# A change to a kernel

A Trainium2 kernel in raw Bass. Each change is traced through the code before it is run; then its result is given, and at the end why.

## The inputs

From the reference program:

~~~python
D_MODEL = 1024
BATCH = 1
SEQ = 512
DEPTH = 1
DEC_BATCH = 8
DEC_SEQ = 1
PAST_LEN = 4096
PAGE_SIZE = 128
A_HEADS = 8
A_HEAD_DIM = 64
A_WIDTH = A_HEADS * A_HEAD_DIM
DECAY_RANK = 64
ICLR_RANK = 64
GATE_RANK = 128
GN_EPS = 64e-5
B_HEADS = 8
B_HEAD_DIM = 64
B_WIDTH = B_HEADS * B_HEAD_DIM
Q_BLOCK = 128
SHIFT_COLS = 3 * A_WIDTH + DECAY_RANK + ICLR_RANK + GATE_RANK
FOX_COLS = 3 * B_WIDTH + B_HEADS
GATE_COLS = 2 * D_MODEL
IN_COLS = SHIFT_COLS + FOX_COLS + GATE_COLS
A_SPLITS = [A_WIDTH, 2 * A_WIDTH, 3 * A_WIDTH, 3 * A_WIDTH + DECAY_RANK, 3 * A_WIDTH + DECAY_RANK + ICLR_RANK]
PEER_HEADS = 8
PEER_N_KEYS = 128
PEER_N_EXPERTS = PEER_N_KEYS * PEER_N_KEYS
PEER_TOPK = 16
PEER_QDIM = 256
PEER_HALF = PEER_QDIM // 2
PEER_BLOCK = 128
DN_ALPHA = (2.0 * DEPTH) ** 0.25
DN_BETA = (8.0 * DEPTH) ** -0.25
LN_EPS = 1e-5
kernel_name = 'rwkv7_fox_peer_hybrid_step'
~~~

The reference program's inputs, by name, type and shape:

~~~text
x_prompt: float32 [1, 512, 1024]
x_sample: float32 [8, 1, 1024]
cache_k: float32 [1, 320, 128, 8, 64]
cache_v: float32 [1, 320, 128, 8, 64]
cache_logf: float32 [1, 320, 128, 8]
state_wkv: float32 [1, 8, 8, 64, 64]
state_shift: float32 [1, 8, 1792]
page_table: int32 [8, 32]
c_prompt: float32 [1, 1024]
c_sample: float32 [8, 1024]
w_ada: float32 [1, 1024, 6144]
b_ada: float32 [1, 6144]
w_in: float32 [1, 1024, 5384]
mu_shift: float32 [1, 1792]
w0: float32 [1, 512]
w2_decay: float32 [1, 64, 512]
a0: float32 [1, 512]
a2_iclr: float32 [1, 64, 512]
g2_gate: float32 [1, 128, 512]
k_k: float32 [1, 512]
k_a: float32 [1, 512]
r_k: float32 [1, 8, 64]
ln_x_w: float32 [1, 512]
ln_x_b: float32 [1, 512]
b_forget: float32 [1, 8]
w_up_a: float32 [1, 512, 1024]
w_up_b: float32 [1, 512, 1024]
w_o: float32 [1, 1024, 1024]
ln1_g: float32 [1, 1024]
ln1_b: float32 [1, 1024]
peer_wq: float32 [1, 1024, 2048]
peer_keys1: float32 [1, 128, 128]
peer_keys2: float32 [1, 128, 128]
peer_u: float32 [1, 16384, 1024]
peer_v: float32 [1, 16384, 1024]
ln2_g: float32 [1, 1024]
ln2_b: float32 [1, 1024]
~~~

## The kernel

This version passes the check below. Parts that the changes do not touch are left out, as marked.

~~~python
from contextlib import ExitStack
from itertools import chain
import numpy as np
import concourse.bass as bass
from concourse import mybir
P = 128
D = 1024
KD = D // P
T = 512
NT = T // P
NS = 8
TT = T + NS
H = 8
HD = 64
W = H * HD
NC = W // P
# ... lines 17 to 26 left out
C = 64
# ... lines 28 to 30 left out
PH = 8
KEYS = 128
TOP = 16
SLOTS = PH * TOP
BLOCK = P // TOP
HEADS = NT * PH
# ... lines 37 to 41 left out
DECAY = float(np.exp(-0.5))
SCALE = HD ** -0.5
NEG = -1.0e30
LOW = -3.0e38
CONST = {}
_at = 0
# ... lines 48 to 53 stand in the diff
CONST_COLS = _at
CONST_B = CONST["causal"][0]
CONST_C = CONST["gmask"][0]
CONST_D = CONST["part"][0]
PAR = {}
_at = 0
for _name, _n in [("mu_shift", MS), ("w0", NC), ("a0", NC), ("k_k", NC), ("k_a", NC), ("r_k", NC),
                  ("ln_x_w", NC), ("ln_x_b", NC), ("b_ada", 16)]:
    PAR[_name] = (_at, _n)
    _at += _n
PAR_ROWS = _at
def constants():
    c = np.zeros((P, CONST_COLS), np.float32)
    p = np.arange(P)
    def put(name, value):
        at, n = CONST[name]
        c[:value.shape[0], at:at + n] = value
    put("ident", np.eye(P))
    put("headones", (p[:, None] // HD == p[None, :] // HD) * 1.0)
    put("ones", np.ones((P, P)))
    put("causal", np.where(p[None, :] <= p[:, None], 0.0, NEG))
    s, t = (p % C)[:, None], np.arange(C)[None, :]
    put("gmask", np.concatenate([s < t, s <= t], 1) * 1.0)
    put("suffix", ((p[:, None] // PAGES == p[None, :] // PAGES) & (p[:, None] > p[None, :])) * 1.0)
# ... lines 78 to 80 left out
        lv.append((s // (2 * b) == t // (2 * b)) & (s % (2 * b) < b) & (t % (2 * b) >= b))
    put("levels", np.concatenate(lv, 1) * 1.0)
    put("reset", np.broadcast_to((np.arange(T) % C != 0) * 1.0, (P, T)))
    rows = np.zeros((NS + 1, NS + 1, P))
# ... lines 85 to 90 stand in the diff
    put("part", (part[:, None] == np.arange(BLOCK)[None, :]) * 1.0)
    put("half", (part[:, None] == np.arange(BLOCK)[None, :]) * 0.5)
    put("block", (block[:, None] == np.arange(TOP)[None, :]) * 1.0)
    put("place", ((32 * block + p % 32)[:, None] == np.arange(TOP * 32)[None, :]) * 1.0)
    put("iota", np.broadcast_to(np.arange(TOP) * 1.0, (P, TOP)))
    return c
(LOAD, PROJ, FOX, SAMPLE, PRE, CHAIN, NORM, LATE) = range(8)
GROUPS = ((0, 2 * P), (2 * P, 2 * P + NS))
# ... lines 99 to 101 left out
def place_buffers(buffers, limit):
    best = None
    for seed in range(3000):
        spread = np.random.RandomState(seed).uniform(0.0, 1.0, (2, len(buffers)))
# ... lines 106 to 117 left out
            top = max(top, at + n)
        if top <= limit:
            return placed
        best = min(best or top, top)
# ... lines 122 to 128 stand in the diff
    ("logf_rows", 2 * D, LOAD, LOAD), ("prefix", 2 * D, LOAD, LOAD), ("page_tot", 64, LOAD, LOAD),
    ("ada_t", 16 * 9, LOAD, PROJ), ("ada_rows", 2 * P, LOAD, LOAD), ("h_t", KD * TT, LOAD, FOX), ("gate_rows", 2 * T, FOX, SAMPLE), ("gate_s", 16 * NS, FOX, SAMPLE), ("w_f", KD * H, LOAD, PROJ),
    ("hs_pad", KD * 32, LOAD, FOX), ("srow", 2 * P, PROJ, FOX),
    ("wring0", 4096, LOAD, PRE), ("wring1", 4096, LOAD, PRE), ("wlate0", 2048, CHAIN, LATE), ("wlate1", 2048, CHAIN, LATE),
    ("mix", MS * TT, PROJ, NORM), ("prev", MS * TT, PROJ, PROJ), ("z9", MS * 9, PROJ, FOX),
    ("shift_out", 512, FOX, SAMPLE),
    ("q_t", NC * T, PROJ, FOX), ("k_t", NC * T, PROJ, FOX), ("v_rows", NT * W, PROJ, FOX),
    ("k_rows", W, FOX, SAMPLE), ("f", TT, PROJ, SAMPLE), ("f2", TT, PROJ, FOX), ("logf_out", NT * H, PROJ, SAMPLE),
    ("qs", W, PROJ, SAMPLE), ("ks", W, PROJ, SAMPLE), ("vs", W, PROJ, CHAIN), ("bf", 16, LOAD, PROJ),
    ("qb", NS * W, PROJ, SAMPLE), ("pages", RING * W, PROJ, CHAIN), ("scores", H * 256, PROJ, CHAIN),
    ("bias", H * 256, LOAD, SAMPLE), ("small", 585, SAMPLE, SAMPLE), ("pn_rows", NS * H, SAMPLE, CHAIN),
    ("probs", 3 * T, FOX, FOX), ("probs_t", 2 * T, FOX, FOX), ("rowstat", 3 * NT * H, FOX, FOX),
    ("b_out", NC * TT, FOX, LATE),
    ("lora", 512 * 2, LOAD, PRE),
    ("bk", NC * NCH * P, PRE, CHAIN), ("rk", NC * NCH * P, PRE, CHAIN), ("kk", NC * TT, SAMPLE, PRE),
    ("sig", NC * TT, SAMPLE, PRE), ("iclr", NC * TT, SAMPLE, PRE), ("t1", NC * TT, SAMPLE, PRE),
    ("svec", 6 * NC * NS, PRE, PRE), ("shead", 6 * HD, PRE, CHAIN),
    ("wkv", 2048, PRE, CHAIN), ("wkv_tmp", 2048, CHAIN, CHAIN), ("gate", NC * TT, SAMPLE, NORM), ("lam", NC * NCH, PRE, CHAIN),
    ("so_rows", W, CHAIN, CHAIN), ("vm", 2 * W, CHAIN, CHAIN),
    ("g", 2 * H * P, CHAIN, CHAIN), ("bkn", 2 * NC * P, CHAIN, CHAIN), ("uv", 3 * W, CHAIN, CHAIN),
    ("inv", 2 * NC * C, CHAIN, CHAIN), ("inv_t", 2 * NC * C, CHAIN, CHAIN), ("y", 2 * NC * C, CHAIN, CHAIN),
    ("xt", 2 * NC * C, CHAIN, CHAIN), ("r_sb", NC * C, CHAIN, CHAIN), ("state", NC * C, CHAIN, CHAIN), ("zeros", NC * C, CHAIN, CHAIN),
    ("o_t", NC * TT, CHAIN, LATE),
    ("n1", NC * TT, NORM, NORM), ("n2", NC * TT, NORM, NORM), ("mixed", KD * SPAN, LATE, LATE), ("sg", 3 * SPAN, NORM, LATE),
    ("x2", D, NORM, LATE), ("bc", 3 * D, NORM, LATE), ("bmod", 2 * 512, SAMPLE, PRE), ("an_rows", 2 * P, SAMPLE, PRE),
    ("ln", 2 * D, NORM, LATE), ("x1", NT * D, LATE, LATE), ("h2", 5 * D, LATE, LATE),
    ("key_t", 2 * P, LATE, LATE), ("key_rows", 2 * P, NORM, LATE),
    ("qp", 4 * SPAN, LATE, LATE), ("score_rows", 512, LATE, LATE), ("ta", 2048, LATE, LATE), ("tb", 2048, LATE, LATE),
    ("idx", 5 * SLOTS, LATE, LATE), ("coef", 5 * SLOTS, LATE, LATE), ("top", 1536, LATE, LATE),
    ("rows", ROW_RING * D, LATE, LATE), ("spread", 2 * TOP * 32, LATE, LATE), ("pick_i", 2 * P, LATE, LATE), ("idx_t", 2 * P, LATE, LATE),
    ("ids_row", NS * PAGES, LOAD, CHAIN), ("ids_col", 2, LOAD, LOAD), ("svalue", 32, PRE, CHAIN),
    ("so_col", 32, CHAIN, CHAIN), ("idx_f", SLOTS, LATE, LATE), ("idx_s", NS, LATE, LATE),
    ("coef_s", NS * NS, LATE, LATE), ("gelu", 448, LATE, LATE),
# ... lines 162 to 190 left out
def psum_jobs():
    jobs = []
    def ring(*names):
        jobs.extend((n, None) for n in names)
    def fixed(bank, name):
        jobs.append((name, bank))
    ring("c_t", "ada0", "par", "ada1", "adat0", "ada2", "adat1", "ada3", "adat2", "adat3")
    ring(*[f"x{t}_{u}" for t in range(NT) for u in range(2)], "xs", "shift_t", "suffix", *[f"bias{u}" for u in range(4)])
    ring("qs", *[f"q{c}" for c in range(NC)], *[f"qb{b}" for b in range(NS)])
    ring("ks", *[f"k{c}" for c in range(NC)], "vs", *[f"v{t}" for t in range(NT)], "f", "fs")
    for m in range(MS):
        if m % 4 == 0:
            ring(f"zs{m // 4}")
        ring(f"z{m}")
        if m in Z_TURN:
            ring(f"zt{m // 4}")
    ring("logf")
    for i in range(NT * H + 3):
        if i < NT * H:
            ring(f"qk{i}")
        if i < 32 and i % 2 == 0:
            ring(f"gc{i // 2}")
        if i < 32 and i % 8 == 1:
            ring(f"gs{i // 8}")
        if i < 32 and i % 8 == 3:
            ring(f"gt{i // 8}")
        if i in ROWS_OUT:
            ring(ROWS_OUT[i])
        if 2 <= i < NT * H + 2:
            ring(f"pt{i - 2}")
        if i >= 3 and (i - 3) % H == 0:
            fixed(6, f"o{(i - 3) // H}")
# ... lines 223 to 229 stand in the diff
    for gp in range(NG):
        for n in (2 * gp, 2 * gp + 1):
            ring(f"bk{n}", f"gm{n}_0", f"gm{n}_1")
        for m in (range(0, 3) if gp == 0 else range(2 * gp + 1, 2 * gp + 3)):
            ring(f"vw{m}")
        if gp in SUMS_AT:
            ring(f"vt{SUMS_AT[gp]}")
        for lv in range(LEVELS):
            ring(f"iy{gp}_{lv}", *([f"inv{gp}_{lv}"] if 0 < lv < LEVELS - 1 else []), *([f"invt{gp}_{lv}"] if lv else []))
        for n in (2 * gp, 2 * gp + 1):
            ring(f"r{n}", f"u{n}", f"oc{n}", f"st{n}")
# ... lines 241 to 247 stand in the diff
        fixed(i % (5 if wide else 2), name)
    for i, name in enumerate(late_jobs(1)):
        fixed(i % 2, name)
    for n in range(HEADS):
# ... lines 252 to 263 left out
    for name, bank in jobs:
# ... lines 265 to 287 left out
def hybrid_step(nc, x_prompt, x_sample, cache_k, cache_v, cache_logf, state_wkv, state_shift, page_table,
# ... lines 289 to 301 left out
    JOB = psum_jobs()
# ... lines 303 to 307 left out
    with ctx:
# ... lines 309 to 311 left out
        def sem(name):
            return ctx.enter_context(nc.semaphore(name))
        def buf(name):
            at, n, _, _ = PLACE[name]
            return arena[:, at:at + n]
        def const(name):
            at, n = CONST[name]
            part, base = (("const", 0) if at < CONST_B else ("const_b", CONST_B) if at < CONST_C else
                          ("const_c", CONST_C) if at < CONST_D else ("const_d", CONST_D))
            return buf(part)[:, at - base:at - base + n]
# ... lines 322 to 324 left out
        eye = const("eye").rearrange("p (b t) -> p b t", b=NS)
        stats = buf("stats")
        par = buf("par")[:, 0:PAR_ROWS]
        par_more = buf("par")[:, PAR_ROWS:PAR_ROWS + 24]
        one_minus_mu, one_minus_ka = par_more[:, 0:MS], par_more[:, MS:MS + NC]
        def param(name, a=0, b=None):
            at, n = PAR[name]
            return par[:, at + a:at + (n if b is None else b)]
# ... lines 333 to 336 left out
        c_t = blocks("c_t", KD)
# ... lines 338 to 351 left out
        kk, sig, iclr, t1, gate = (blocks(x, NC) for x in ("kk", "sig", "iclr", "t1", "gate"))
# ... lines 353 to 355 left out
        svec = buf("svec").rearrange("p (i c b) -> p i c b", i=6, c=NC)
# ... lines 357 to 360 left out
        r_sb, state, o_t = blocks("r_sb", NC), blocks("state", NC), blocks("o_t", NC)
        n1, n2, mixed, sg = blocks("n1", NC), blocks("n2", NC), blocks("mixed", KD), blocks("sg", 3)
# ... lines 363 to 367 left out
        key_t, qp, score_rows = blocks("key_t", 2), buf("qp").rearrange("p (s e n) -> p s e n", s=2, e=2), blocks("score_rows", 2)
        scratch_s = nc.dram_tensor("scratch_scores", (P, 2048), F32, kind="Internal").ap()
        wlate = [buf("wlate0"), buf("wlate1")]
# ... lines 371 to 376 stand in the diff
        bank_full = [sem(f"bank_full{i}") for i in range(8)]
        bank_free = [sem(f"bank_free{i}") for i in range(8)]
        phase_end = sem("phase_end")
        vector_step, scalar_step = sem("vector_step"), sem("scalar_step")
        consts_in, masks_in, x_in, c_in, par_in, shift_in = sem("consts_in"), sem("masks_in"), sem("x_in"), sem("c_in"), sem("par_in"), sem("shift_in")
# ... lines 382 to 427 left out
        dev_squares = sem("dev_squares")
# ... lines 429 to 433 left out
        f_log = sem("f_log")
        shifted = sem("shifted")
        exps_ready = sem("exps_ready")
# ... lines 437 to 443 stand in the diff
        gate_exps = sem("gate_exps")
        gelu_arg = sem("gelu_arg")
        gelu_tanh = sem("gelu_tanh")
# ... lines 447 to 472 left out
        WEIGHTS += [(f"an{j}", [(wada[:, :, 2 * D + 512 * j:2 * D + 512 * (j + 1)], 0, 512)]) for j in range(8)]
# ... lines 474 to 495 left out
        def full(e, job):
            bank, n = JOB[job]
            e.wait_ge(bank_full[bank], n + 1)
        def read(e, job):
            bank, n = JOB[job]
            e.wait_ge(bank_free[bank], n + 1)
        def bank(job):
            return bank_of[JOB[job][0]]
        def make_link(e, step):
            count = [0]
            def link(ins, job=None, signal=None, at=None):
                if job is not None:
                    ins.then_inc(bank_free[JOB[job][0]], 1)
                    e.wait_ge(bank_free[JOB[job][0]], JOB[job][1] + 1)
                elif signal is not None:
                    ins.then_inc(signal, 1)
                    e.wait_ge(signal, at)
                else:
                    count[0] += 1
                    ins.then_inc(step, 1)
                    e.wait_ge(step, count[0])
            def tick(ins):
                count[0] += 1
                ins.then_inc(step, 1)
# ... lines 520 to 533 left out
        def _(sp):
            def load(dst, src, signal):
                sp.dma_start(dst, src).then_inc(signal, 16)
            def store(dst, src):
                sp.dma_start(dst, src).then_inc(stored, 16)
# ... lines 539 to 579 left out
            sp.sem_inc(proj_stored, 1)
# ... lines 581 to 606 left out
            for j in range(8):
                if j == 2:
                    sp.wait_ge(phase_end, 3 * (SAMPLE + 1))
# ... lines 610 to 629 left out
            sp.wait_ge(phase_end, 3 * (PRE + 1))
# ... lines 631 to 637 left out
            sp.sem_inc(wkv_stored, 1)
# ... lines 639 to 642 left out
            sp.sem_inc(wkv_stored, 1)
# ... lines 644 to 663 left out
            sp.wait_ge(phase_end, 3 * (CHAIN + 1))
# ... lines 665 to 729 left out
        def _(pool):
# ... lines 731 to 735 left out
            pool.wait_ge(phase_end, 3 * (LOAD + 1))
# ... lines 737 to 749 left out
            pool.wait_ge(phase_end, 3 * (CHAIN + 1))
# ... lines 751 to 765 left out
        def _(pe):
            mm = nc.tensor.matmul
            def begin(job):
                b, n = JOB[job]
                if n:
                    pe.wait_ge(bank_free[b], n)
                return bank_of[b]
            def end(ins, job):
                ins.then_inc(bank_full[JOB[job][0]], 1)
# ... lines 775 to 797 left out
            def modulations(job, bias=None):
# ... lines 799 to 804 left out
                if bias is not None:
                    scale = bias // 2 == 2
# ... lines 807 to 837 left out
            pe.wait_ge(masks_in, 16)
# ... lines 839 to 895 left out
            for i in range(NT * H + 3):
# ... lines 897 to 936 left out
                if i >= 3:
                    j = i - 3
                    t, h = divmod(j, H)
                    a, c = HD * (h % 2), h // 2
                    if h == 0:
                        o6 = begin(f"o{t}")
                    read(pe, f"pt{j}")
                    ins = product_of(o6[a:a + HD, P * c:P * (c + 1)],
                                  [(v_rows[:, k, HD * h:HD * (h + 1)], probs_t[:, j % 2, P * k:P * (k + 1)])
# ... lines 946 to 949 left out
            def late_modulations(j):
                pe.wait_ge(bmod_in[j % 2], 16 * (j // 2 + 1))
                modulations(f"an{j}", bias=j)
            def head_sums(name, src):
# ... lines 954 to 959 stand in the diff
            pe.wait_ge(snew_ready, 1)
            end(product_of(begin("s_new")[:, 0:64], [(ones[0:8, :], sm(8, 72)[0:8, :])]), "s_new")
            pe.wait_ge(lora_in, 48)
            pe.wait_ge(lora_ready, 2)
            o = begin("lora_s")
            for i in (0, 2):
                w, x = kinds[i]
                for c in range(NC):
                    at = (NC * i + c) * NS
                    ins = mm(o[:, at:at + NS], w[:, P * c:P * (c + 1)], x[:, T:TT], start=True, stop=True)
# ... lines 970 to 972 left out
            for c in range(NC):
                ins = mm(o[:, NS * c:NS * (c + 1)], w[:, P * c:P * (c + 1)], x[:, T:TT], start=True, stop=True)
# ... lines 975 to 979 left out
            for name, (w, x) in zip(("dec", "iclr", "gate"), kinds):
                for c in range(NC):
                    end(mm(begin(f"{name}{c}")[:, :], w[:, P * c:P * (c + 1)], x[:, 0:T], start=True, stop=True), f"{name}{c}")
            late_modulations(0)
            late_modulations(1)
# ... lines 985 to 993 stand in the diff
                    o = begin(f"svec{i}")
                    for c in range(NC):
                        ins = turn(o[0:8, P * c:P * (c + 1)], svec[:, i, c, :])
                    end(ins, f"svec{i}")
            def page_values(first, last):
                for k in range(first, last):
                    n, pg = k // PAGES, k % PAGES
                    if pg == 0:
                        pe.wait_ge(sums_zero, 2)
                        begin(f"vo{n}")
                    a = 32 * (pg % 4)
                    vo = bank(f"vo{n}")[a:a + H, :]
                    if pg == 0:
                        mm(vo, pn_rows[0:8, n, :], buf("vs")[0:8, :], start=True, stop=False)
                    j = pg % RING
                    pe.wait_ge(page_loaded[j], 16 * (32 + 4 * n + pg // RING + 1))
                    mm(vo, scores[:, :, n * PAGES + pg], pages[:, j, :],
                       start=0 < pg < 4, stop=pg >= PAGES - 4).then_inc(page_free[j], 1)
                    if pg == PAGES - 1:
                        pe.drain().then_inc(bank_full[JOB[f"vo{n}"][0]], 1)
            def page_point(gp, point):
# ... lines 1015 to 1021 stand in the diff
                    pe.wait_ge(rk_product, 1)
                    head_sums("bonus", buf("bk")[:, 0:NC * TT].rearrange("p (c t) -> p c t", c=NC))
                page_values(8 * j, 8 * (j + 1))
                if j == 5:
                    sample_vectors()
            end_phase(pe, PRE)
            vflat = buf("mix")
            def channels(gp):
                o = begin(f"vt{gp}")
                for n in (2 * gp, 2 * gp + 1):
                    read(pe, f"vo{n}")
                    for c in range(NC):
                        at = 2 * ((n % 2) * NC + c)
                        ins = mm(o[:, at:at + 2], buf("vm")[0:VROWS, W * (n % 2) + P * c:W * (n % 2) + P * (c + 1)],
                                 fold[0:VROWS, 2 * c:2 * c + 2], start=True, stop=True)
                end(ins, f"vt{gp}")
            for gp in range(NG):
                chunks = (2 * gp, 2 * gp + 1)
                for n in chunks:
# ... lines 1041 to 1044 left out
                    for u in range(2):
                        o = begin(f"gm{n}_{u}")
                        for i in range(4):
                            a = HD * u
                            ins = mm(o[:, P * i:P * (i + 1)], bk[a:a + HD, i, n, :], rk[a:a + HD, i, n, :],
# ... lines 1050 to 1088 left out
                for n in chunks:
# ... lines 1090 to 1094 left out
                    for h, c, a in heads:
                        mm(o[a:a + C, C * c:C * (c + 1)], rk[a:a + C, c, n, 0:C], state[a:a + C, c, :], start=False, stop=False)
                    for h, c, a in heads:
                        ins = mm(o[a:a + C, C * c:C * (c + 1)], g[:, e2, h, 0:C], uv[:, s, h, :], start=False, stop=c == NC - 1)
                    end(ins, f"r{n}")
                    page_point(gp, 3 * LEVELS + 3 * e2)
                    read(pe, f"r{n}")
                    o = begin(f"u{n}")
                    for h, c, a in heads:
                        ins = mm(o[a:a + C, C * c:C * (c + 1)], inv_t[a:a + C, NC * e2 + c, :], r_sb[a:a + C, c, :],
# ... lines 1105 to 1107 left out
                    read(pe, f"u{n}")
                    o = begin(f"oc{n}")
                    open_sums(o)
                    for h, c, a in heads:
                        mm(o[a:a + C, C * c:C * (c + 1)], state[a:a + C, c, :], rk[a:a + C, c, n, C:P], start=False, stop=False)
                    for h, c, a in heads:
                        ins = mm(o[a:a + C, C * c:C * (c + 1)], uv[:, s, h, :], g[:, e2, h, C:P], start=False, stop=c == NC - 1)
                    end(ins, f"oc{n}")
                    o = begin(f"st{n}")
                    for h, c, a in heads:
                        ins = mm(o[a:a + C, C * c:C * (c + 1)], bkn[:, e2, c, a:a + C], uv[:, s, h, :],
# ... lines 1119 to 1126 left out
            pe.wait_ge(state_ready, NCH + 1)
            o = begin("state")
            for c in range(NC):
                ins = turn(o[0:64, P * c:P * (c + 1)], state[:, c, :])
# ... lines 1131 to 1146 stand in the diff
                ins = turn(o[:, P * i:P * (i + 1)], buf("key_rows")[:, P * i:P * (i + 1)])
            end(ins, "keys")
            def late_weight(name):
                i = LATE_AT[name]
# ... lines 1151 to 1159 left out
            def first_group(now):
# ... lines 1161 to 1166 left out
                for i, (what, t, h) in enumerate(QUERIES):
# ... lines 1168 to 1171 left out
                    elif what == "p":
                        if h == 0:
                            read(pe, f"h2{t}_1")
# ... lines 1175 to 1187 left out
            def stage(g, now):
                first, span = GROUPS[g]
# ... lines 1190 to 1193 left out
                for q, (br, m) in enumerate(MIXES):
# ... lines 1195 to 1197 left out
                    src = o_t if br == "A" else b_out
# ... lines 1199 to 1252 left out
            def expert_values(t, x):
# ... lines 1254 to 1266 left out
                if x == SLOTS - 1:
                    for u in range(2):
                        pe.drain().then_inc(bank_full[JOB[f"y{t}_{u}"][0]], 1)
# ... lines 1270 to 1276 left out
            first, rest = stage(0, now), stage(1, now)
# ... lines 1278 to 1309 left out
            for u in range(2):
                pe.drain().then_inc(bank_full[JOB[f"ys_{u}"][0]], 1)
        @block.scalar
        def _(act):
            link = make_link(act, scalar_step)
            fn = nc.scalar.activation
            def take(job, out, src, func=ACT.Copy, last=True, **more):
                full(act, job)
                link(fn(out, src, func, **more), job=job if last else None)
# ... lines 1319 to 1334 left out
            bias = blocks("bias", H)
# ... lines 1336 to 1416 left out
            def modulations(js):
                for j in js:
                    if j >= 2:
                        act.wait_ge(mod_out[j % 2], 64 * (j // 2))
                    take(f"an{j}", buf("an_rows")[:, P * (j % 2):P * (j % 2 + 1)], bank(f"an{j}")[:, 0:P])
            link(fn(mix[0:64, 12, :], mix[0:64, 12, :], ACT.Tanh), signal=lora_ready, at=1)
            link(fn(mix[:, 13, :], mix[:, 13, :], ACT.Sigmoid), signal=lora_ready, at=2)
            lo = bank("lora_s")
            for c in range(NC):
                take("lora_s", sig[:, c, T:TT], lo[:, NS * c:NS * (c + 1)], ACT.Sigmoid, last=False,
                     bias=param("w0", c, c + 1))
            for c in range(NC):
                take("iclr_s", iclr[:, c, T:TT], bank("iclr_s")[:, NS * c:NS * (c + 1)], ACT.Sigmoid, last=c == NC - 1,
                     bias=param("a0", c, c + 1))
            take("lora_s", gate[:, :, T:TT], lo[:, 2 * NC * NS:3 * NC * NS].rearrange("p (c b) -> p c b", c=NC))
            for c in range(NC):
                take(f"dec{c}", sig[:, c, 0:T], bank(f"dec{c}")[:, :], ACT.Sigmoid, bias=param("w0", c, c + 1))
            for c in range(NC):
                take(f"iclr{c}", iclr[:, c, 0:T], bank(f"iclr{c}")[:, :], ACT.Sigmoid, bias=param("a0", c, c + 1))
# ... lines 1436 to 1438 left out
            link(fn(buf("scores"), buf("scores"), ACT.Exp))
            link(fn(sm(329, 393), sm(329, 393), ACT.Exp), signal=exps_ready, at=1)
            modulations(range(2))
            act.wait_ge(gates_out[0], 9 * 16)
            act.wait_ge(gates_out[1], 8 * 16)
            act.wait_ge(shift_stored, 4 * 32)
# ... lines 1445 to 1457 stand in the diff
                take(f"svec{i}", buf("kk" if i < 4 else "sig")[0:8, at:at + W], bank(f"svec{i}")[0:8, :])
            modulations(range(6, 8))
            act.wait_ge(mod_out[0], 4 * 64)
            act.wait_ge(mod_out[1], 4 * 64)
            end_phase(act, PRE)
            def channels(gp):
                o = bank(f"vt{gp}")[:, 0:4 * NC].rearrange("p (b c e) -> p e c b", b=2, e=2)
                for e in range(2):
                    part = slice(C * e, C * (e + 1))
                    take(f"vt{gp}", b_out[part, :, T + 2 * gp:T + 2 * gp + 2], o[part, e, :, :], last=e == 1)
# ... lines 1468 to 1471 left out
            for gp in range(NG):
# ... lines 1473 to 1489 left out
                for n in chunks:
                    take(f"r{n}", buf("r_sb"), bank(f"r{n}")[:, 0:NC * C])
                    take(f"oc{n}", o_t[:, :, C * n:C * (n + 1)], bank(f"oc{n}")[:, 0:NC * C].rearrange("p (c t) -> p c t", c=NC))
            sums_done(7)
            take("so", o_t[:, :, T:TT], bank("so")[:, 0:NC * NS].rearrange("p (c b) -> p c b", c=NC))
            take("state", buf("y")[0:64, 0:512], bank("state")[0:64, :])
            channels(NG - 1)
            act.wait_ge(wkv_stored, 2)
# ... lines 1498 to 1509 stand in the diff
                act.wait_ge(var_ready, count)
                link(fn(stats[0:n, 14:15], stats[0:n, 13:14], ACT.Sqrt, bias=eps[0:n, 0:1]), signal=root_ready, at=count)
            def gate_sigmoid(g, q):
                span = GROUPS[g][1]
                i = 16 * g + q
                act.wait_ge(sg_in[i % 3], 16 * (i // 3 + 1))
                fn(sg[:, i % 3, 0:span], sg[:, i % 3, 0:span], ACT.Sigmoid).then_inc(sg_ready, 1)
# ... lines 1517 to 1520 left out
            def first_group(now):
                root(P, 1)
                turned(0, 0)
                for i, (what, t, h) in enumerate(QUERIES):
# ... lines 1525 to 1529 left out
                    elif what == "p":
                        if h:
                            full(act, f"s{t}_{h - 1}")
# ... lines 1533 to 1536 left out
            def second_group(now):
# ... lines 1538 to 1540 left out
                span = GROUPS[1][1]
# ... lines 1542 to 1552 left out
                for h in range(PH + 1):
# ... lines 1554 to 1559 left out
                    if h:
                        yield from until(ASK_AT + 10 * h + 8)
                        part = slice(256 * (h - 1), 256 * h)
# ... lines 1563 to 1569 left out
            def gate_exp(n):
                act.wait_ge(gate_ready, n + 1)
                rows_of, t, part = (P, n // PH, slice(TOP * (n % PH), TOP * (n % PH + 1))) if n < HEADS else (NS, NT, slice(0, SLOTS))
                link(fn(coef[0:rows_of, t, part], coef[0:rows_of, t, part], ACT.Exp), signal=gate_exps, at=n + 1)
            def gelu_exp(n):
                act.wait_ge(gelu_arg, n + 1)
                part = gelu[:, TOP * (n % 2):TOP * (n % 2 + 1)] if n < HEADS else gelu[:, 32:32 + NS]
# ... lines 1577 to 1580 left out
            first, rest = first_group(now), second_group(now)
# ... lines 1582 to 1601 left out
        def _(dve):
            link = make_link(dve, vector_step)
            tt, ts, stt = nc.vector.tensor_tensor, nc.vector.tensor_scalar, nc.vector.scalar_tensor_tensor
            red = nc.vector.tensor_reduce
            MUL, ADD, SUB, MAX, MIN = ALU.mult, ALU.add, ALU.subtract, ALU.max, ALU.min
# ... lines 1607 to 1610 left out
            nc.vector.memset(buf("c_t"), 0.0).then_inc(c_zero, 1)
# ... lines 1612 to 1647 left out
            for j in range(RING):
                dve.sem_inc(page_free[j], 1)
# ... lines 1650 to 1705 left out
            link(stt(s8[:, 0:8], s8[:, 0:8], SCALE, f[0:8, T:TT], MUL, SUB))
            link(tt(s8[:, 8:72].rearrange("p (h b) -> p h b", h=H), along(s8[:, 0:8], [8, H, NS], 2),
                    along(ident[0:8, 0:8], [8, H, NS], 1), MUL), signal=snew_ready, at=1)
            full(dve, "s_new")
            link(nc.vector.tensor_copy(sm(72, 136), bank("s_new")[:, 0:64]), job="s_new")
            link(tt(buf("scores"), buf("scores"), buf("bias"), ADD))
            by_pair = buf("scores").rearrange("p (x g) -> p x g", g=PAGES)
            link(red(sm(136, 200), by_pair, AX.X, MAX))
            link(tt(sm(136, 200), sm(136, 200), sm(72, 136), MAX), signal=max_ready, at=1)
            full(dve, "max_t")
            link(red(sm(200, 201)[0:64, :], bank("max_t")[0:64, 0:P], AX.X, MAX), job="max_t")
            link(ts(sm(201, 265)[0:64, :], ident[0:64, 0:64], sm(200, 201)[0:64, :], None, MUL), signal=diag_ready, at=1)
            full(dve, "max_b")
# ... lines 1719 to 1721 left out
            R, K, V = mix[:, 0:NC, :], mix[:, NC:2 * NC, :], mix[:, 2 * NC:3 * NC, :]
            whole = [P, NC, TT]
            link(tt(kk, K, along(param("k_k"), whole, 2), MUL))
            link(tt(t1, kk, kk, MUL), signal=squares_ready, at=1)
            dve.wait_ge(exps_ready, 1)
            link(red(sm(393, 457), by_pair, AX.X, ADD), signal=sum_ready, at=1)
            full(dve, "sum_b")
            link(tt(sm(457, 521), bank("sum_b")[:, 0:64], sm(329, 393), ADD), job="sum_b")
            link(nc.vector.reciprocal(sm(457, 521), sm(457, 521)))
            link(tt(by_pair, by_pair, along(sm(457, 521), [P, 64, PAGES], 2), MUL))
            link(tt(sm(521, 585), sm(329, 393), sm(457, 521), MUL))
# ... lines 1733 to 1751 stand in the diff
            link(tt(K, K, iclr, MUL))
            rkp = buf("bk")[:, 0:NC * TT].rearrange("p (c t) -> p c t", c=NC)
            link(tt(rkp, R, K, MUL))
            link(tt(rkp, rkp, along(param("r_k"), whole, 2), MUL), signal=rk_product, at=1)
            dve.wait_ge(masks_in, 32)
            for c in range(NC):
# ... lines 1758 to 1769 stand in the diff
            link(nc.vector.tensor_copy(svec[:, 5, :, :], R[:, :, T:TT]))
            link(nc.vector.tensor_copy(lam, chunked(sig)[:, :, :, C - 1]))
            link(tt(rk[:, :, :, C:P], chunked(R), chunked(sig), MUL), signal=svec_ready, at=1)
            for c in range(NC):
                full(dve, f"bonus{c}")
                link(tt(R[:, c, 0:T], bank(f"bonus{c}")[:, :], V[:, c, 0:T], MUL), job=f"bonus{c}")
            full(dve, "bonus_s")
            link(tt(R[:, :, T:TT], bank("bonus_s")[:, 0:NC * NS].rearrange("p (c b) -> p c b", c=NC), V[:, :, T:TT], MUL),
                 job="bonus_s")
            for a, first, second in ((0, t1, K), (C, K, t1)):
                link(tt(bk[a:a + C, :, :, 0:C], chunked(first, a, a + C), chunked(iclr, a, a + C), MUL))
                link(tt(bk[a:a + C, :, :, C:P], chunked(second, a, a + C), chunked(iclr, a, a + C), MUL))
            end_phase(dve, PRE)
            def sample_state():
                dve.wait_ge(state_in, 16)
                dve.wait_ge(heads_in, 48)
                S = buf("wkv").rearrange("p (i j) -> p i j", j=HD)
                X = buf("wkv_tmp").rearrange("p (i j) -> p i j", j=HD)
                sh = blocks("shead", 6)
                sv, half = buf("svalue"), [P, 32, HD]
# ... lines 1790 to 1814 left out
            for gp in range(NG):
# ... lines 1816 to 1831 left out
                full(dve, f"iy{gp}_0")
                link(tt(buf("inv"), buf("inv"), bank(f"iy{gp}_0")[:, :], SUB), job=f"iy{gp}_0")
                level(1)
                for lv in range(1, LEVELS):
                    if lv + 1 < LEVELS:
                        full(dve, f"iy{gp}_{lv}")
                        level(lv + 1)
                    if lv < LEVELS - 1:
                        full(dve, f"inv{gp}_{lv}")
                        link(tt(buf("inv"), buf("inv"), bank(f"inv{gp}_{lv}")[:, :], SUB), job=f"inv{gp}_{lv}")
                    full(dve, f"invt{gp}_{lv}")
# ... lines 1843 to 1845 left out
                for n in chunks:
                    full(dve, f"u{n}")
                    o = bank(f"u{n}")[:, 0:NC * C].rearrange("p (c i) -> p c i", c=NC)
                    pairs = uv.rearrange("p s (c e) i -> p s c e i", e=2)
                    link(ts(pairs[0:C, n % 3, :, 0, :], o[0:C], -1.0, None, MUL))
                    link(ts(pairs[C:P, n % 3, :, 1, :], o[C:P], -1.0, None, MUL), job=f"u{n}")
                    full(dve, f"st{n}")
# ... lines 1853 to 1855 left out
                            link(nc.vector.memset(removed[a:a + C, n % 3, :, a // C, :], 0.0))
                    link(tt(state, state, along(lam[:, :, n], [P, NC, C], 2), MUL), signal=state_ready, at=n + 2)
            dve.wait_ge(heads_out, 48)
# ... lines 1859 to 1878 stand in the diff
            def done(n):
                dve.wait_ge(vector_step, n)
            def stage(g, now):
                span = GROUPS[g][1]
# ... lines 1883 to 1885 left out
                for q, (br, m) in enumerate(MIXES):
                    yield from until(MIX_AT + 3 * q)
                    if g and q == 0:
                        full(dve, f"pq0_1_{2 * PH - 1}")
                    slot = (16 * g + q) % 3
                    dve.wait_ge(sg_ready, 16 * g + q + 1)
                    full(dve, up_job(g, q))
                    o = bank(up_job(g, q))[:, 0:span]
                    if br == "A":
                        link(tt(mixed[:, m, 0:span], sg[:, slot, 0:span], o, MUL), job=up_job(g, q))
                    else:
                        link(tt(sg[:, slot, 0:span], sg[:, slot, 0:span], o, MUL))
                        ins = tt(mixed[:, m, 0:span], mixed[:, m, 0:span], sg[:, slot, 0:span], ADD)
                        link(ins, job=up_job(g, q))
                    yield
                dve.sem_inc(mixed_ready, 1)
                dve.wait_ge(an_in, 48)
                def projected(t, u):
                    part = slice(256 * u, 256 * (u + 1))
                    n = P if t < NT else NS
                    full(dve, f"wo{g}_{u}_{t}")
                    o = bank(f"wo{g}_{u}_{t}")[0:n, 0:256]
                    if t < NT:
                        link(tt(x1[0:n, t, part], o, bc[0:n, 0, part], MUL), job=f"wo{g}_{u}_{t}")
                    else:
                        link(nc.vector.tensor_copy(x1_s[:, part], o), job=f"wo{g}_{u}_{t}")
# ... lines 1912 to 1971 left out
            def choose(t, h):
# ... lines 1973 to 1977 left out
                src = sample_scores if t == NT else buf("ta" if t % 2 == 0 else "tb")
                src = src[0:m, 256 * h:256 * (h + 1)].rearrange("p (e n) -> p e n", e=2)
# ... lines 1980 to 2034 left out
                part = slice(h * TOP, (h + 1) * TOP)
# ... lines 2036 to 2041 left out
                tt(coef[:, t, part], cv, cv[:, 0:1].to_broadcast([P, TOP]), SUB).then_inc(gate_ready, 1)
# ... lines 2043 to 2049 left out
                tt(pick_i[:, i % 2, :].rearrange("p (i k) -> p i k", i=BLOCK), along(ids, [P, BLOCK, TOP], 1),
                   along(const("part"), [P, BLOCK, TOP], 2), MUL).then_inc(ids_ready, 1)
                yield
            def index_columns(n):
# ... lines 2054 to 2058 left out
                dve.sem_inc(idx_t_ready, 1)
# ... lines 2060 to 2086 left out
            def gelu_last(n):
# ... lines 2088 to 2097 left out
                tt(pick_w[:, n % 2, :].rearrange("p (i k) -> p i k", i=BLOCK), along(y, [P, BLOCK, TOP], 1),
                   along(const("half"), [P, BLOCK, TOP], 2), MUL).then_inc(coef_ready, 1)
# ... lines 2100 to 2115 left out
            def output(t, n):
                dve.wait_ge(last_mods_in, 64)
                for u in range(2):
                    part = slice(512 * u, 512 * (u + 1))
# ... lines 2120 to 2199 left out
            for b in range(NS):
                row = gathered_row(("us", NT, b))
                wait_row(dve, ("us", NT, b))
                for u in range(2):
                    full(dve, f"hb{b}_{u}")
                    part = slice(512 * u, 512 * (u + 1))
# ... lines 2206 to 2209 left out
                dve.sem_inc(row_free[PLACE_IN_RING["us", NT, b] % ROW_RING], 1)
# ... lines 2211 to 2248 left out
~~~

## The check

Each version is built for the chip and then run in the instruction-level simulator with its race detector on. The run must end, and the outputs must be finite and agree with the reference within bounds. A version can fail by a data race, a semaphore race, a deadlock, NaN or inf, wrong values, a read of memory that it has not written, or a refusal by the build. The simulator fills memory that was never written with NaN and refuses most reads of bytes that still belong to an earlier tile.

## Change 1, to the kernel above

~~~diff
--- before.py
+++ after.py
@@ -48,6 +48,7 @@
 for _name, _n in [("ident", P), ("ones", P), ("rows", (NS + 1) * P), ("iota", TOP), ("eye", NS * NS), ("fold", H), ("headones", P),
                   ("causal", P), ("suffix", P),
                   ("gmask", P), ("levels", LEVELS * C), ("reset", T),
+                  ("hsel", NC * 32), ("hspread", NC * P), ("center", P),
                   ("part", BLOCK), ("half", BLOCK), ("block", TOP), ("place", TOP * 32)]:
     CONST[_name] = (_at, _n)
     _at += _n
@@ -85,6 +86,10 @@
     for n in range(NS + 1):
         rows[n, n] = 1.0
     put("rows", rows.reshape(NS + 1, (NS + 1) * P))
+    head = 2 * np.arange(NC)[None, :, None]
+    put("hsel", (np.arange(32)[None, None, :] == head + (p // HD)[:, None, None]).reshape(P, NC * 32) * 1.0)
+    put("hspread", ((p % 32)[:, None, None] == head + (p // HD)[None, None, :]).reshape(P, NC * P) * 1.0)
+    put("center", np.eye(P) - (p[:, None] // HD == p[None, :] // HD) / HD)
     put("eye", np.broadcast_to(np.eye(NS).reshape(1, NS * NS), (P, NS * NS)))
     put("fold", (p[:, None] % 32 == np.arange(H)[None, :]) * 1.0)
     part, block = p % BLOCK, 4 * (p % 32 // BLOCK) + p // 32
@@ -122,7 +127,7 @@
     raise AssertionError((best, limit))
 BUFFERS = [
     ("const", CONST_B, LOAD, LATE), ("const_b", CONST_C - CONST_B, LOAD, FOX),
-    ("const_c", CONST_D - CONST_C, SAMPLE, CHAIN), ("const_d", CONST_COLS - CONST_D, LATE, LATE), ("par", PAR_ROWS + 24, LOAD, NORM), ("c_t", KD * 32, LOAD, PRE),
+    ("const_c", CONST_D - CONST_C, SAMPLE, NORM), ("inv_norm", P + NS, SAMPLE, NORM), ("const_d", CONST_COLS - CONST_D, LATE, LATE), ("par", PAR_ROWS + 24, LOAD, NORM), ("c_t", KD * 32, LOAD, PRE),
     ("stats", 16, LOAD, LATE), ("eps", 2, LOAD, LATE),
     ("x_rows", NT * D, LOAD, LOAD), ("xs_rows", D, LOAD, LOAD), ("c_rows", 2 * D, LOAD, LOAD),
     ("par_rows", P, LOAD, LOAD), ("shift_rows", SHIFT, LOAD, LOAD), ("shift_t", MS * NS, LOAD, PROJ),
@@ -223,7 +228,7 @@
     fixed(7, "lora_s")
     fixed(6, "iclr_s")
     ring("s_new", "max_t", "max_b", *[f"{x}{c}" for x in ("dec", "iclr", "gate") for c in range(NC)], "an0", "an1", "sum_b")
-    ring(*[f"norm{c}" for c in range(NC)], "norm_s", *[f"an{j}" for j in range(2, 5)])
+    ring("norm", *[f"nb{c}" for c in range(NC)], "nb_s", *[f"an{j}" for j in range(2, 5)])
     ring(*[f"bonus{c}" for c in range(NC)], "bonus_s", "an5", *[f"svec{i}" for i in range(6)], "an6", "an7")
     fixed(6, "vo0")
     fixed(7, "vo1")
@@ -241,7 +246,8 @@
     for n in range(2, NS):
         fixed(6 + n % 2, f"vo{n}")
     ring("so", "state", f"vt{NG - 1}")
-    ring(*[f"{x}{g}_{c}" for x in ("mean", "var") for g in range(2) for c in range(NC)])
+    for g in range(2):
+        ring(*[f"dev{g}_{c}" for c in range(NC)], f"var{g}", *[f"rs{g}_{c}" for c in range(NC)])
     names, wide = ["keys", *late_jobs(0)], True
     for i, name in enumerate(names):
         wide = wide and name != f"pq0_{QUERIES[EAGER][1]}_{2 * QUERIES[EAGER][2]}"
@@ -371,6 +377,8 @@
         idx_u, idx_f, idx_s = buf("idx").bitcast(U32), buf("idx_f"), buf("idx_s").bitcast(U32)
         coef, coef_cols = blocks("coef", 5), buf("coef")
         coef_s, gelu, eps = blocks("coef_s", NS), buf("gelu"), buf("eps")
+        hsel, hspread = const("hsel").rearrange("p (c x) -> p c x", c=NC), const("hspread").rearrange("p (c x) -> p c x", c=NC)
+        inv_norm = buf("inv_norm")
         gathered, idx_t = blocks("rows", ROW_RING), buf("idx_t").bitcast(U32)
         spread = buf("spread").rearrange("p (s b x) -> p s b x", s=2, b=TOP)
         pick_w, pick_i, sample_scores = blocks("key_rows", 2), blocks("pick_i", 2), buf("o_t")[:, 0:2048]
@@ -437,7 +445,7 @@
         norm_ready = sem("norm_ready")
         pre_acts = sem("pre_acts")
         logs_ready = sem("logs_ready")
-        dev_ready = sem("dev_ready")
+        roots_ready, inverse_ready = sem("roots_ready"), sem("inverse_ready")
         var_ready = sem("var_ready")
         root_ready = sem("root_ready")
         gate_ready = sem("gate_ready")
@@ -954,6 +962,22 @@
                 for c in range(NC):
                     end(mm(begin(f"{name}{c}")[:, :], const("headones"), src[:, c, 0:T], start=True, stop=True), f"{name}{c}")
                 end(mm(begin(f"{name}_s")[:, 0:NC * NS], const("headones"), src[:, :, T:TT], start=True, stop=True), f"{name}_s")
+            def quarter_sums(job, src, step, n):
+                o = begin(job)
+                for c in range(NC):
+                    for j in range(4):
+                        ins = mm(o[32 * j:32 * (j + 1), 0:n], hsel[:, c, :], src[:, c, step * j:step * j + n],
+                                 start=c == 0, stop=c == NC - 1)
+                end(ins, job)
+            def quarter_spread(jobs, step):
+                banks = [begin(job) for job in jobs]
+                for i in range(4):
+                    for j in range(4):
+                        c = (i + j) % NC
+                        ins = mm(banks[c][:, step * j:step * (j + 1)], hspread[32 * j:32 * j + H, c, :],
+                                 inv_norm[32 * j:32 * j + H, 0:step], start=True, stop=True)
+                        if i == 3:
+                            end(ins, jobs[c])
             lora = buf("lora")
             kinds = [(lora[0:64, 0:512], mix[0:64, 12, :]), (lora[64:128, 0:512], mix[64:128, 12, :]),
                      (lora[:, 512:1024], mix[:, 13, :])]
@@ -985,9 +1009,9 @@
             pe.wait_ge(sum_ready, 1)
             end(product_of(begin("sum_b")[:, 0:64], [(ones, sm(393, 457))]), "sum_b")
             pe.wait_ge(squares_ready, 1)
-            head_sums("norm", t1)
+            pe.wait_ge(masks_in, 32)
+            quarter_sums("norm", t1, P, P + NS)
             end_phase(pe, SAMPLE)
-            pe.wait_ge(masks_in, 32)
             def sample_vectors():
                 pe.wait_ge(svec_ready, 1)
                 for i in range(6):
@@ -1015,7 +1039,14 @@
                 at = 2 * PAGES + 2 * (24 * gp + point)
                 if point % 2 == 0:
                     page_values(at, at + 4)
-            page_values(0, 16)
+            page_values(0, 4)
+            pe.wait_ge(inverse_ready, 1)
+            quarter_spread([f"nb{c}" for c in range(NC)], P)
+            o = begin("nb_s")
+            for c in range(NC):
+                ins = mm(o[:, NS * c:NS * (c + 1)], hspread[96:96 + H, c, :], inv_norm[96:96 + H, P:P + NS], start=True, stop=True)
+            end(ins, "nb_s")
+            page_values(4, 16)
             for j in range(2, 8):
                 late_modulations(j)
                 if j == 4:
@@ -1131,16 +1162,15 @@
             end(ins, "state")
             channels(NG - 1)
             end_phase(pe, CHAIN)
-            def group_sums(name, g, src):
-                first, span = GROUPS[g]
+            for grp in range(2):
+                first, span = GROUPS[grp]
                 for c in range(NC):
-                    end(mm(begin(f"{name}{g}_{c}")[:, 0:span], const("headones"), src[:, c, first:first + span],
-                           start=True, stop=True), f"{name}{g}_{c}")
-            for grp in range(2):
-                group_sums("mean", grp, o_t)
-            for grp in range(2):
+                    end(mm(begin(f"dev{grp}_{c}")[:, 0:span], const("center"), o_t[:, c, first:first + span],
+                           start=True, stop=True), f"dev{grp}_{c}")
                 pe.wait_ge(dev_squares, grp + 1)
-                group_sums("var", grp, n2)
+                quarter_sums(f"var{grp}", n2[:, :, first:first + span], span // 4, span // 4)
+                pe.wait_ge(inverse_ready, 2 + grp)
+                quarter_spread([f"rs{grp}_{c}" for c in range(NC)], span // 4)
             pe.wait_ge(key_in, 32)
             o = begin("keys")
             for i in range(2):
@@ -1445,13 +1475,13 @@
             act.wait_ge(krows_out, NT * 16)
             end_phase(act, SAMPLE)
             act.wait_ge(norm_ready, 1)
-            link(fn(buf("t1"), buf("t1"), ACT.Sqrt), signal=pre_acts, at=1)
+            link(fn(inv_norm, inv_norm, ACT.Sqrt), signal=roots_ready, at=1)
             modulations(range(2, 5))
             act.wait_ge(logs_ready, 1)
-            link(fn(buf("sig"), buf("sig"), ACT.Exp, scale=-DECAY), signal=pre_acts, at=2)
+            link(fn(buf("sig"), buf("sig"), ACT.Exp, scale=-DECAY), signal=pre_acts, at=1)
             act.wait_ge(logs_ready, 2)
             link(fn(buf("sig"), buf("iclr"), ACT.Exp, scale=-DECAY))
-            link(fn(buf("iclr"), buf("iclr"), ACT.Exp, scale=DECAY), signal=pre_acts, at=3)
+            link(fn(buf("iclr"), buf("iclr"), ACT.Exp, scale=DECAY), signal=pre_acts, at=2)
             modulations(range(5, 6))
             for i in range(6):
                 at = W * i if i < 4 else W * (i - 4)
@@ -1498,12 +1528,16 @@
             end_phase(act, CHAIN)
             for grp in range(2):
                 a, n = GROUPS[grp]
-                act.wait_ge(dev_ready, grp + 1)
-                link(fn(n2[:, :, a:a + n], n1[:, :, a:a + n], ACT.Square), signal=dev_squares, at=grp + 1)
-            for grp in range(2):
-                a, n = GROUPS[grp]
                 for c in range(NC):
-                    take(f"var{grp}_{c}", n2[:, c, a:a + n], bank(f"var{grp}_{c}")[:, 0:n], ACT.Sqrt, scale=1.0 / HD, bias=eps[:, 1:2])
+                    full(act, f"dev{grp}_{c}")
+                    ins = fn(n2[:, c, a:a + n], bank(f"dev{grp}_{c}")[:, 0:n], ACT.Square)
+                    link(ins, signal=dev_squares if c == NC - 1 else None, at=grp + 1)
+                full(act, f"var{grp}")
+                if grp:
+                    full(act, f"rs{grp - 1}_{NC - 1}")
+                ins = fn(inv_norm[:, 0:n // 4], bank(f"var{grp}")[:, 0:n // 4], ACT.Sqrt, scale=1.0 / HD, bias=eps[:, 1:2])
+                link(ins, job=f"var{grp}")
+                act.sem_inc(roots_ready, 1)
             act.wait_ge(a_ready, 2)
             take("keys", buf("key_t"), bank("keys")[:, 0:2 * P])
             def root(n, count):
@@ -1733,19 +1767,21 @@
             link(tt(pn_rows[0:8], s8[:, 521:585].rearrange("p (h b) -> p b h", h=H), along(ident[0:8, 0:8], [8, NS, H], 2),
                     MUL))
             end_phase(dve, SAMPLE)
-            for c in range(NC):
-                full(dve, f"norm{c}")
-                link(ts(t1[:, c, 0:T], bank(f"norm{c}")[:, :], 1e-24, None, MAX), job=f"norm{c}")
-            full(dve, "norm_s")
-            link(ts(t1[:, :, T:TT], bank("norm_s")[:, 0:NC * NS].rearrange("p (c b) -> p c b", c=NC), 1e-24, None, MAX),
-                 job="norm_s")
+            full(dve, "norm")
+            link(ts(inv_norm, bank("norm")[:, 0:P + NS], 1e-24, None, MAX), job="norm")
+            dve.sem_inc(norm_ready, 1)
             read(dve, "gate3")
             for b in (6, 7):
                 nc.vector.memset(bank_of[b][:, :], 0.0).then_inc(sums_zero, 1)
-            link(nc.vector.tensor_copy(svec[:, 4, :, :], V[:, :, T:TT]), signal=norm_ready, at=1)
-            dve.wait_ge(pre_acts, 1)
-            link(nc.vector.reciprocal(t1, t1))
-            link(tt(kk, kk, t1, MUL))
+            link(nc.vector.tensor_copy(svec[:, 4, :, :], V[:, :, T:TT]))
+            dve.wait_ge(roots_ready, 1)
+            link(nc.vector.reciprocal(inv_norm, inv_norm), signal=inverse_ready, at=1)
+            for c in range(NC):
+                full(dve, f"nb{c}")
+                link(tt(kk[:, c, 0:T], kk[:, c, 0:T], bank(f"nb{c}")[:, :], MUL), job=f"nb{c}")
+            full(dve, "nb_s")
+            link(tt(kk[:, :, T:TT], kk[:, :, T:TT], bank("nb_s")[:, 0:NC * NS].rearrange("p (c b) -> p c b", c=NC), MUL),
+                 job="nb_s")
             link(tt(t1, kk, iclr, MUL))
             for c in range(NC):
                 link(ts(iclr[:, c, :], iclr[:, c, :], param("k_a", c, c + 1), one_minus_ka[:, c:c + 1], MUL, ADD))
@@ -1758,12 +1794,12 @@
                 link(nc.vector.tensor_tensor_scan(iclr[:, c, 0:T], const("reset"), sig[:, c, 0:T], 0.0, MUL, ADD))
             link(nc.vector.tensor_copy(iclr[:, :, T:TT], sig[:, :, T:TT]))
             link(tt(sig, iclr, sig, SUB), signal=logs_ready, at=1)
-            dve.wait_ge(pre_acts, 2)
+            dve.wait_ge(pre_acts, 1)
             def chunked(x, a=0, b=P):
                 return x[a:b, :, 0:T].rearrange("p c (n t) -> p c n t", n=NCH)
             link(nc.vector.tensor_copy(svec[:, 1, :, :], kk[:, :, T:TT]))
             link(tt(rk[:, :, :, 0:C], chunked(kk), chunked(sig), MUL), signal=logs_ready, at=2)
-            dve.wait_ge(pre_acts, 3)
+            dve.wait_ge(pre_acts, 2)
             link(nc.vector.tensor_copy(svec[:, 0, :, :], sig[:, :, T:TT]))
             link(nc.vector.tensor_copy(svec[:, 2, :, :], t1[:, :, T:TT]))
             link(nc.vector.tensor_copy(svec[:, 3, :, :], K[:, :, T:TT]))
@@ -1859,20 +1895,20 @@
             end_phase(dve, CHAIN)
             for grp in range(2):
                 a, n = GROUPS[grp]
+                part = slice(a, a + n)
                 for c in range(NC):
-                    full(dve, f"mean{grp}_{c}")
-                    link(stt(n1[:, c, a:a + n], bank(f"mean{grp}_{c}")[:, 0:n], -1.0 / HD, o_t[:, c, a:a + n], MUL, ADD),
-                         job=f"mean{grp}_{c}")
-                dve.sem_inc(dev_ready, 1)
-            for grp in range(2):
-                a, n = GROUPS[grp]
-                part = slice(a, a + n)
-                read(dve, f"var{grp}_{NC - 1}")
-                link(nc.vector.reciprocal(n2[:, :, part], n2[:, :, part]))
-                link(tt(n1[:, :, part], n1[:, :, part], n2[:, :, part], MUL))
+                    full(dve, f"dev{grp}_{c}")
+                    link(nc.vector.tensor_copy(n1[:, c, part], bank(f"dev{grp}_{c}")[:, 0:n]))
+                dve.wait_ge(dev_squares, grp + 1)
                 for c in range(NC):
-                    link(ts(n1[:, c, part], n1[:, c, part], param("ln_x_w", c, c + 1), param("ln_x_b", c, c + 1), MUL, ADD))
-                link(tt(n1[:, :, part], n1[:, :, part], R[:, :, part], ADD))
+                    dve.sem_inc(bank_free[JOB[f"dev{grp}_{c}"][0]], 1)
+                dve.wait_ge(roots_ready, 2 + grp)
+                link(nc.vector.reciprocal(inv_norm[:, 0:n // 4], inv_norm[:, 0:n // 4]), signal=inverse_ready, at=2 + grp)
+                for c in range(NC):
+                    full(dve, f"rs{grp}_{c}")
+                    link(stt(n1[:, c, part], n1[:, c, part], param("ln_x_w", c, c + 1), bank(f"rs{grp}_{c}")[:, 0:n], MUL, MUL),
+                         job=f"rs{grp}_{c}")
+                    link(stt(n1[:, c, part], n1[:, c, part], param("ln_x_b", c, c + 1), R[:, c, part], ADD, ADD))
                 link(tt(o_t[:, :, part], n1[:, :, part], gate[:, :, part], MUL), signal=a_ready, at=grp + 1)
             norms = [0]
             tick = link.tick
~~~

### Trace

1. Hunks in order.
- CONST gains `hsel` (128 columns), `hspread` (512) and `center` (128) inside const_c, and `constants()` fills them.
- `const_c` now lives SAMPLE to NORM. A new buffer `inv_norm` has P+NS = 136 columns.
- PSUM jobs: `norm{c}`/`norm_s` become `norm`, `nb{c}`, `nb_s`. `mean`/`var` become `dev{g}_{c}`, `var{g}`, `rs{g}_{c}`.
- Semaphores: `dev_ready` goes, `roots_ready` and `inverse_ready` arrive.
- PE gains `quarter_sums` and `quarter_spread`, an earlier `masks_in` wait, a split of `page_values(0, 16)`, and a new group-norm loop.
- ACT: Sqrt now works on `inv_norm`, `pre_acts` is renumbered 1 and 2, and the square reads PSUM.
- DVE: inverse norm, multiplication by `nb`, a PSUM copy of `dev`, and the `rs` scaling.

2. Constants. `hsel[p, c, x]` is 1 where x = 2c + p//64, so x covers 0 to 7 and the other 24 output rows are zero. `hspread[p, c, m]` is 1 where p%32 = 2c + m//64, which is its transpose in each quadrant. `center` is eye minus headones/64, symmetric, so the product is o minus its head mean. The arithmetic matches the removed `-1.0 / HD` form.

3. `quarter_sums("norm", t1, P, P + NS)`. j=0 reads columns 0:136, j=1 reads 128:264, j=3 reads 384:520, and TT is 520. Each writes 32 partitions at 32j. Is `start=c == 0` safe four times in one bank? The Trainium skill's PSUM page says the clear reaches only the bank in the quadrants written, and the four j are four quadrants. All 128 partitions are written, so `inv_norm` has no unwritten row. Zero rows become 1e-24 by MAX, hence no infinity.

4. `quarter_spread`. i=0 gives (j,c) = 00, 11, 22, 33; i=1 gives 01, 12, 23, 30; i=3 gives 03, 10, 21, 32. Each bank receives column blocks 0, 1, 2, 3 once, and its `end` is on its fourth write. Could different row tiles meet in one bank? Four neighbours always name four banks. The next use of a bank by another row tile is three instructions later: 11 at position 1, then 01 at position 4. Tile 0 is itself busy with position 0 until then. A small overlap is possible in principle, since starts are a few nanoseconds apart; the printed lines cannot exclude it, but the rotation is built against it.

5. `nb_s` reads `inv_norm[96:104, 128:136]`, which is j=3 plus 128 = tokens 512:520. Correct.

6. PRE order. DVE writes `inv_norm`, increments `norm_ready`, zeroes banks 6 and 7, then waits for `roots_ready` 1. ACT waits for `norm_ready` 1, takes the root and signals. PE runs `page_values(0, 4)`, which needs `sums_zero` 2, given by DVE before its wait. Then PE waits for `inverse_ready` 1. No cycle. The begin order norm, nb0..3, nb_s, an2.. equals the ring order. `pre_acts` 1 and 2 match both sides. `t1` is rewritten only after `full(dve, "norm")`, so PE has finished reading it.

7. `masks_in` 32 moved before `end_phase(pe, SAMPLE)`. Would the load wait for that phase end? The issuing SP lines are left out; const_c has started at SAMPLE, which suggests an earlier load. Not guessed further.

8. Group norm sizes. GROUPS give span 256 and 264, quarters 64 and 66; 4·66 = 264, ending at 520. `inv_norm[:, 0:66]` fits in 136.

9. Reuse of `inv_norm` by group 1. ACT waits for `full(act, "var1")` and for `rs0_3`. The `end` of `rs0_3` is at i=3, j=0, with three readers after it. Is that too early? `var1` comes later on PE, and the TensorE page says matmuls complete in program order, so `full(var1)` covers all sixteen. Closed by that wait, not by the `rs` one.

10. Semaphores there. `roots_ready` reaches 2 and 3 by `act.sem_inc` after a link that has waited. `inverse_ready` reaches 2 and 3 and PE waits for `2 + grp`. `dev_squares` is signalled only at c=3. `bank_free` of each dev bank is incremented once, by DVE, after its copies and after `dev_squares`, so PE cannot overwrite the bank early. A ring of six would need only banks already freed by then.

11. Who reads a dev bank, and when? ACT: `full(act, f"dev{grp}_{c}")`, then `fn(n2..., bank(f"dev{grp}_{c}")[:, 0:n], ACT.Square)`. DVE: `full(dve, f"dev{grp}_{c}")`, then `tensor_copy(n1[:, c, part], bank(f"dev{grp}_{c}")[:, 0:n])`. Both wait for the same `bank_full` value and nothing else. For grp=0, c=0 both engines have passed `end_phase` CHAIN and stand at this wait, so one PE increment releases both onto the same bank, all four quadrants, 256 columns each.

12. Is any order between them? `dve.wait_ge(dev_squares, grp + 1)` stands after the four copies. It orders the release of the bank, not the copy against the square. ACT waits for nothing from DVE. The trips c=1, 2, 3 are alike, and group 1 repeats it. The PSUM page of the Trainium skill counts ScalarE read with VectorE read on one bank × quadrant as a collision, which raises an error and returns wrong data. The removed code had DVE alone read `mean`, and ACT square `n1` from SBUF.

13. Remaining operands. `stt(n1, ln_x_w, bank(rs))` has one PSUM tensor; the second `stt` has none. Biases and R are as before. `a_ready` follows all `rs` reads, so `const_c` and `inv_norm` are idle by its value 2. Growth is 904 columns, about 3.6 KB, part of it over longer lifetimes; the limit and packing are not shown, so no sum can be formed.

14. Weighing. Values, counts and waits agree. The one rule met and broken in printed lines is the simultaneous ACT and DVE read of the dev banks, on practically every schedule. It yields equal values if only data order is checked, so a pass remains possible should the checker ignore read against read. The forecast is a PSUM bank conflict at `dev0_0`; next in risk are the row tiles of step 4 and the unseen packing.

Verdict before the run: it fails with a data race (chance of passing: 47 in 100).

### Result

The version failed with a data race.

~~~text
PsumBankConflict: PSUM bank conflict (core 0): PE WRITE(bank3) and the earlier PE WRITE(bank3) both use PSUM bank 3, partitions 0-31, and nothing orders them: the earlier instruction is PE instruction #1329 and engine PE is only synchronized with PE instructions through #1322. PSUM collision: two Tensor Engine matmuls from different row tiles (stationary operands at SBUF partitions 32 and 0, tiling mode 32x128) write the same PSUM bank quadrant (partitions 0-127 and 0-127) without ordering. The PE array runs different row tiles of one tiling mode concurrently; on trn2 this is NRT error 1004 (PSUM_COLLISION) at 4 or more fp32 columns per matmul and silently wrong sums at 1-2 columns.
Prior Instruction I-6741 :  PE Matmult out=[dt.float32@bank3_set+128:[[512, 128], [1, 128]]] in=[dt.float32@arena_set+1726584:[[53205, 8], [1, 128]], dt.float32@arena_set+1725976:[[53205, 8], [1, 128]]] start_tensor_calc=True stop_tensor_calc=True tile_size=(32, 128) tile_position=(32, 0) 
Current Instruction I-6744 :  PE Matmult out=[dt.float32@bank3_set:[[512, 128], [1, 128]]] in=[dt.float32@arena_set+24024:[[53205, 8], [1, 128]], dt.float32@arena_set+23416:[[53205, 8], [1, 128]]] start_tensor_calc=True stop_tensor_calc=True tile_size=(32, 128) tile_position=(0, 0) 
~~~

## Trying a fix

Step 4 leaves this overlap open. Both matmuls come from `quarter_spread`: I-6741 has row tile 32 and writes columns from 128, so i=0, j=1, c=1. I-6744 has row tile 0 and column 0 of the same bank3, so i=1, j=0, c=1. PE is synchronized with itself only through #1322, while the earlier write is #1329. The rotation `c = (i + j) % NC` spaces the row tiles but waits for nothing.

A repair can order them or keep them in separate banks. Giving bank j to row tile j, with the four c blocks side by side, needs no new semaphore; readers must follow, for `nb` and `rs`. Steps 11 and 12 name a second unordered pair, the ACT and DVE reads of each `dev` bank, which `dev_squares` can order.

~~~diff
--- before.py
+++ after.py
@@ -972,11 +972,10 @@
             def quarter_spread(jobs, step):
                 banks = [begin(job) for job in jobs]
-                for i in range(4):
+                for c in range(NC):
                     for j in range(4):
-                        c = (i + j) % NC
-                        ins = mm(banks[c][:, step * j:step * (j + 1)], hspread[32 * j:32 * j + H, c, :],
+                        ins = mm(banks[j][:, step * c:step * (c + 1)], hspread[32 * j:32 * j + H, c, :],
                                  inv_norm[32 * j:32 * j + H, 0:step], start=True, stop=True)
-                        if i == 3:
-                            end(ins, jobs[c])
+                        if c == NC - 1:
+                            end(ins, jobs[j])
             lora = buf("lora")
             kinds = [(lora[0:64, 0:512], mix[0:64, 12, :]), (lora[64:128, 0:512], mix[64:128, 12, :]),
@@ -1777,7 +1776,8 @@
             dve.wait_ge(roots_ready, 1)
             link(nc.vector.reciprocal(inv_norm, inv_norm), signal=inverse_ready, at=1)
-            for c in range(NC):
-                full(dve, f"nb{c}")
-                link(tt(kk[:, c, 0:T], kk[:, c, 0:T], bank(f"nb{c}")[:, :], MUL), job=f"nb{c}")
+            for j in range(4):
+                full(dve, f"nb{j}")
+                link(tt(kk[:, :, P * j:P * (j + 1)], kk[:, :, P * j:P * (j + 1)],
+                        bank(f"nb{j}")[:, 0:NC * P].rearrange("p (c t) -> p c t", c=NC), MUL), job=f"nb{j}")
             full(dve, "nb_s")
             link(tt(kk[:, :, T:TT], kk[:, :, T:TT], bank("nb_s")[:, 0:NC * NS].rearrange("p (c b) -> p c b", c=NC), MUL),
@@ -1897,17 +1897,19 @@
                 a, n = GROUPS[grp]
                 part = slice(a, a + n)
+                dve.wait_ge(dev_squares, grp + 1)
                 for c in range(NC):
                     full(dve, f"dev{grp}_{c}")
-                    link(nc.vector.tensor_copy(n1[:, c, part], bank(f"dev{grp}_{c}")[:, 0:n]))
-                dve.wait_ge(dev_squares, grp + 1)
-                for c in range(NC):
-                    dve.sem_inc(bank_free[JOB[f"dev{grp}_{c}"][0]], 1)
+                    link(nc.vector.tensor_copy(n1[:, c, part], bank(f"dev{grp}_{c}")[:, 0:n]), job=f"dev{grp}_{c}")
                 dve.wait_ge(roots_ready, 2 + grp)
                 link(nc.vector.reciprocal(inv_norm[:, 0:n // 4], inv_norm[:, 0:n // 4]), signal=inverse_ready, at=2 + grp)
+                for j in range(4):
+                    at = a + n // 4 * j
+                    quarter = slice(at, at + n // 4)
+                    full(dve, f"rs{grp}_{j}")
+                    link(tt(n1[:, :, quarter], n1[:, :, quarter],
+                            bank(f"rs{grp}_{j}")[:, 0:n].rearrange("p (c t) -> p c t", c=NC), MUL), job=f"rs{grp}_{j}")
                 for c in range(NC):
-                    full(dve, f"rs{grp}_{c}")
-                    link(stt(n1[:, c, part], n1[:, c, part], param("ln_x_w", c, c + 1), bank(f"rs{grp}_{c}")[:, 0:n], MUL, MUL),
-                         job=f"rs{grp}_{c}")
-                    link(stt(n1[:, c, part], n1[:, c, part], param("ln_x_b", c, c + 1), R[:, c, part], ADD, ADD))
+                    link(ts(n1[:, c, part], n1[:, c, part], param("ln_x_w", c, c + 1), param("ln_x_b", c, c + 1), MUL, ADD))
+                link(tt(n1[:, :, part], n1[:, :, part], R[:, :, part], ADD))
                 link(tt(o_t[:, :, part], n1[:, :, part], gate[:, :, part], MUL), signal=a_ready, at=grp + 1)
             norms = [0]
~~~

Each spread bank now has a single row tile, so no two row tiles meet there; 4 × 128, 4 × 64 and 4 × 66 columns all fit 512. Job names, ring order and bank counts stay. ACT squares all four `dev` banks before DVE copies them, and PE still gets every release, so no cycle appears. The remaining risk is a later fault that the early stop hid, in the group norm or at a left-out buffer reuse. Chance of passing: 82 in 100.

The patched version passed the check.

The run confirms that the build and the simulator accept the patched version; it was not run on a chip. The patch cures the named fault and keeps the four-way spread and the centred sums. The `dev` hunk was not run alone, so its need is not proven by a run. It gives up any overlap of copies with squares: DVE waits for all four squares, where one per bank would do. Both fused `stt` calls, with `ln_x_w` and with `ln_x_b`, are given up too.

## Why change 1 failed

The deciding rule is on the Trainium skill's PSUM page and in the message: different row tiles of one tiling mode may not write one bank × quadrant at once, and software must order them. A chip would be harmed too. The page measured error 1004 at four or more fp32 columns, and these writes have 128 (64 and 66 in the `rs` calls). The old `head_sums` used the full 128-row `const("headones")`, a single row tile.

The trace in hindsight. The right outcome was reached by a wrong cause: step 14 rests on the ACT/DVE read of step 12, while the message names step 4's row tiles.

Step 4 is false in part. "Four neighbours always name four banks" fails: positions 3 to 6 use c = 3, 1, 2, 3. "three instructions later" fails for c=0, reused after seven. "the rotation is built against it" gives no protection, since the rotation only spaces the tiles and nothing orders them.

Step 14's "The one rule met and broken in printed lines" is false, as step 4 holds another, and "at `dev0_0`" should be bank 3, which held `nb1`.

The second fault of steps 11 and 12 is real by the PSUM page, but no run shows it. The patched version lacks it: DVE waits for `dev_squares` at `grp + 1` before its first copy.

Step 7 rested on left-out lines, as did the packing in step 13.

To carry over. When matmuls with K of 64 or less start their stationary operands at different SBUF partitions, list the row tiles that write each PSUM bank. Two different ones of one tiling mode that write the same quadrants of a bank are a fault unless a wait or an explicit drain orders them; PE's queue order is not enough, however the issue order is rotated.
